# Rebalancing how many expert-row units each stage of a group carries, and where ACT, PE and DVE take them

A Trainium2 kernel in raw Bass, reviewed for correctness before it was run.

## The reference

~~~python
import math
import jax, jax.numpy as jnp
from jax import lax
import numpy as np
D_MODEL = 1024
BATCH = 1
SEQ = 1024
DEPTH = 1
MEM_LEN = 256
MLA_HEADS = 8
QK_NOPE_DIM = 64
QK_ROPE_DIM = 32
V_HEAD_DIM = 64
Q_LORA_RANK = 384
KV_LORA_RANK = 256
MLA_OUT = MLA_HEADS * V_HEAD_DIM
CONV_GROUPS = 8
CONV_DIM = 512
CONV_WIDTH = 3
GROUP_DIM = 64
MIX_WIDTH = MLA_OUT + CONV_DIM
IN_PROJ_COLS = Q_LORA_RANK + KV_LORA_RANK + QK_ROPE_DIM + 3 * CONV_DIM
ROPE_THETA = 10000.0
Q_BLOCK = 128
X_HEADS = 4
X_HEAD_DIM = D_MODEL // X_HEADS
PEER_HEADS = 8
PEER_KEYS = 128
PEER_EXPERTS = PEER_KEYS * PEER_KEYS
PEER_QDIM = 128
PEER_TOPK = 16
PEER_BLOCK = 128
EPS = 1e-6
kernel_name = 'hybrid_mla_shortconv_memxattn_peer'
def rmsnorm(t, g):
    tf = t.astype(jnp.float32)
    tf = tf * lax.rsqrt(jnp.mean(tf * tf, axis=-1, keepdims=True) + EPS)
    return (tf * g.astype(jnp.float32)).astype(t.dtype)
def rope_tables(positions, dim, dtype):
    inv = ROPE_THETA ** (-jnp.arange(0, dim, 2, dtype=jnp.float32) / dim)
    ang = positions.astype(jnp.float32)[..., None] * inv
    return jnp.cos(ang).astype(dtype), jnp.sin(ang).astype(dtype)
def apply_rope(t, cos, sin):
    half = t.shape[-1] // 2
    t1, t2 = t[..., :half], t[..., half:]
    return jnp.concatenate([t1 * cos - t2 * sin, t2 * cos + t1 * sin], axis=-1)
def mla_branch(c_q, c_kv, k_rope_raw, cos, sin, g_q, w_uq, g_kv, w_ukv):
    B, S, _ = c_q.shape
    q = (rmsnorm(c_q, g_q) @ w_uq).reshape(B, S, MLA_HEADS, QK_NOPE_DIM + QK_ROPE_DIM)
    q_nope = q[..., :QK_NOPE_DIM]
    q_rope = apply_rope(q[..., QK_NOPE_DIM:], cos[:, :, None, :], sin[:, :, None, :])
    kv = (rmsnorm(c_kv, g_kv) @ w_ukv).reshape(B, S, MLA_HEADS, QK_NOPE_DIM + V_HEAD_DIM)
    k_nope = kv[..., :QK_NOPE_DIM]
    v = kv[..., QK_NOPE_DIM:]
    k_rope = apply_rope(k_rope_raw, cos, sin)
    scale = 1.0 / math.sqrt(QK_NOPE_DIM + QK_ROPE_DIM)
    kpos = jnp.arange(S)
    def block(i):
        start = i * Q_BLOCK
        qn = lax.dynamic_slice_in_dim(q_nope, start, Q_BLOCK, axis=1)
        qr = lax.dynamic_slice_in_dim(q_rope, start, Q_BLOCK, axis=1)
        s = (jnp.einsum('bqhd,bkhd->bhqk', qn, k_nope)
             + jnp.einsum('bqhd,bkd->bhqk', qr, k_rope)).astype(jnp.float32) * scale
        qpos = start + jnp.arange(Q_BLOCK)
        mask = kpos[None, :] <= qpos[:, None]
        s = jnp.where(mask[None, None], s, -jnp.inf)
        p = jax.nn.softmax(s, axis=-1).astype(v.dtype)
        return jnp.einsum('bhqk,bkhd->bqhd', p, v)
    o = lax.map(block, jnp.arange(S // Q_BLOCK))
    return jnp.transpose(o, (1, 0, 2, 3, 4)).reshape(B, S, MLA_OUT)
def short_conv_branch(gate_b, gate_c, hx, conv_w):
    z = gate_c * hx
    zc = lax.conv_general_dilated(
        z, conv_w[:, None, :].astype(z.dtype), window_strides=(1,),
        padding=[(CONV_WIDTH - 1, 0)], dimension_numbers=('NWC', 'WIO', 'NWC'),
        feature_group_count=CONV_DIM)
    return gate_b * zc
def mixer_block(xn, cos, sin, w_in, g_q, w_uq, g_kv, w_ukv, conv_w, g_out, w_o):
    B, S, _ = xn.shape
    proj = xn @ w_in
    o1 = Q_LORA_RANK
    o2 = o1 + KV_LORA_RANK
    o3 = o2 + QK_ROPE_DIM
    o4 = o3 + CONV_DIM
    o5 = o4 + CONV_DIM
    y_mla = mla_branch(proj[..., :o1], proj[..., o1:o2], proj[..., o2:o3],
                       cos, sin, g_q, w_uq, g_kv, w_ukv)
    y_conv = short_conv_branch(proj[..., o3:o4], proj[..., o4:o5], proj[..., o5:], conv_w)
    y = jnp.concatenate([y_mla, y_conv], axis=-1).reshape(B, S, MIX_WIDTH // GROUP_DIM, GROUP_DIM)
    y = rmsnorm(y, g_out.reshape(MIX_WIDTH // GROUP_DIM, GROUP_DIM)).reshape(B, S, MIX_WIDTH)
    return y @ w_o
def memory_xattn(hn, memn, w_xq, w_xkv, w_xo):
    B, S, D = hn.shape
    M = memn.shape[1]
    q = (hn @ w_xq).reshape(B, S, X_HEADS, X_HEAD_DIM)
    kv = (memn @ w_xkv).reshape(B, M, 2, X_HEADS, X_HEAD_DIM)
    k, v = kv[:, :, 0], kv[:, :, 1]
    s = jnp.einsum('bshd,bmhd->bhsm', q, k).astype(jnp.float32) / math.sqrt(X_HEAD_DIM)
    p = jax.nn.softmax(s, axis=-1).astype(v.dtype)
    o = jnp.einsum('bhsm,bmhd->bshd', p, v).reshape(B, S, D)
    return o @ w_xo
def peer_ffn(hn, w_pq, sub_keys, u_experts, v_experts):
    B, S, D = hn.shape
    T = B * S
    xt = hn.reshape(T, D)
    q = (xt @ w_pq).reshape(T, PEER_HEADS, 2, PEER_QDIM // 2)
    s = jnp.einsum('thcd,hcnd->thcn', q, sub_keys).astype(jnp.float32)
    s_top, i_top = lax.top_k(s, PEER_TOPK)
    cand_s = (s_top[:, :, 0, :, None] + s_top[:, :, 1, None, :]).reshape(T, PEER_HEADS, PEER_TOPK * PEER_TOPK)
    cand_i = (i_top[:, :, 0, :, None] * PEER_KEYS + i_top[:, :, 1, None, :]).reshape(T, PEER_HEADS, PEER_TOPK * PEER_TOPK)
    best_s, best_pos = lax.top_k(cand_s, PEER_TOPK)
    experts = jnp.take_along_axis(cand_i, best_pos, axis=-1)
    gates = jax.nn.softmax(best_s, axis=-1).astype(hn.dtype)
    nb = T // PEER_BLOCK
    def block(args):
        xb, eb, gb = args
        u_sel = jnp.take(u_experts, eb, axis=0)
        a = jax.nn.gelu(jnp.einsum('td,thkd->thk', xb, u_sel)) * gb
        v_sel = jnp.take(v_experts, eb, axis=0)
        return jnp.einsum('thk,thkd->td', a, v_sel)
    out = lax.map(block, (xt.reshape(nb, PEER_BLOCK, D),
                          experts.reshape(nb, PEER_BLOCK, PEER_HEADS, PEER_TOPK),
                          gates.reshape(nb, PEER_BLOCK, PEER_HEADS, PEER_TOPK)))
    return out.reshape(B, S, D)
def setup_inputs(seed: int = 0) -> dict:
    key = jax.random.key(seed)
    ks = iter(jax.random.split(key, 32))
    f32 = jnp.float32
    def nrm(shape, scale):
        return jax.random.normal(next(ks), shape, f32) * scale
    def gain(shape):
        return 1.0 + 0.02 * jax.random.normal(next(ks), shape, f32)
    L = DEPTH
    x = jax.random.normal(next(ks), (BATCH, SEQ, D_MODEL), f32)
    mem = jax.random.normal(next(ks), (BATCH, MEM_LEN, D_MODEL), f32)
    offs = jax.random.randint(next(ks), (BATCH, 1), 0, 1024, dtype=jnp.int32)
    positions = offs + jnp.arange(SEQ, dtype=jnp.int32)[None, :]
    return {
        'x': x,
        'mem': mem,
        'positions': positions,
        'g_mix': gain((L, D_MODEL)),
        'w_in': nrm((L, D_MODEL, IN_PROJ_COLS), D_MODEL ** -0.5),
        'g_q': gain((L, Q_LORA_RANK)),
        'w_uq': nrm((L, Q_LORA_RANK, MLA_HEADS * (QK_NOPE_DIM + QK_ROPE_DIM)), Q_LORA_RANK ** -0.5),
        'g_kv': gain((L, KV_LORA_RANK)),
        'w_ukv': nrm((L, KV_LORA_RANK, MLA_HEADS * (QK_NOPE_DIM + V_HEAD_DIM)), KV_LORA_RANK ** -0.5),
        'conv_w': nrm((L, CONV_WIDTH, CONV_DIM), CONV_WIDTH ** -0.5),
        'g_out': gain((L, MIX_WIDTH)),
        'w_o': nrm((L, MIX_WIDTH, D_MODEL), MIX_WIDTH ** -0.5),
        'g_x': gain((L, D_MODEL)),
        'g_mem': gain((L, D_MODEL)),
        'w_xq': nrm((L, D_MODEL, D_MODEL), D_MODEL ** -0.5),
        'w_xkv': nrm((L, D_MODEL, 2 * D_MODEL), D_MODEL ** -0.5),
        'w_xo': nrm((L, D_MODEL, D_MODEL), D_MODEL ** -0.5),
        'g_ffn': gain((L, D_MODEL)),
        'w_pq': nrm((L, D_MODEL, PEER_HEADS * PEER_QDIM), D_MODEL ** -0.5),
        'sub_keys': nrm((L, PEER_HEADS, 2, PEER_KEYS, PEER_QDIM // 2), (PEER_QDIM // 2) ** -0.5),
        'u_experts': nrm((L, PEER_EXPERTS, D_MODEL), D_MODEL ** -0.5),
        'v_experts': nrm((L, PEER_EXPERTS, D_MODEL), PEER_HEADS ** -0.5),
        'g_final': gain((D_MODEL,)),
    }
def reference(x, mem, positions, g_mix, w_in, g_q, w_uq, g_kv, w_ukv, conv_w, g_out, w_o,
              g_x, g_mem, w_xq, w_xkv, w_xo, g_ffn, w_pq, sub_keys, u_experts, v_experts, g_final):
    cos, sin = rope_tables(positions, QK_ROPE_DIM, x.dtype)
    h = x
    for l in range(DEPTH):
        h = h + mixer_block(rmsnorm(h, g_mix[l]), cos, sin, w_in[l], g_q[l], w_uq[l],
                            g_kv[l], w_ukv[l], conv_w[l], g_out[l], w_o[l])
        h = h + memory_xattn(rmsnorm(h, g_x[l]), rmsnorm(mem, g_mem[l]),
                             w_xq[l], w_xkv[l], w_xo[l])
        h = h + peer_ffn(rmsnorm(h, g_ffn[l]), w_pq[l], sub_keys[l], u_experts[l], v_experts[l])
    return rmsnorm(h, g_final)
_drawn_inputs = setup_inputs
def setup_inputs(seed=0):
    import zlib
    import numpy as np
    out = dict(_drawn_inputs(seed))
    spreads = {}
    factors = {'g_q': 3.173, 'g_out': 2.716, 'g_x': 8.0, 'g_mem': 8.0, 'g_ffn': 22.886, 'g_final': 7.96}
    for name, (base, spread) in spreads.items():
        noise = np.random.default_rng([zlib.crc32(name.encode()), seed]).standard_normal(out[name].shape)
        drawn = base * np.exp(spread * noise) if base else spread * noise
        out[name] = __import__('jax').numpy.asarray(drawn.astype(out[name].dtype))
    for name, factor in factors.items():
        out[name] = (out[name] * factor).astype(out[name].dtype)
    return out
~~~

## The kernel before

This version passed the check below.

Parts that the change does not touch are left out, as marked.

~~~python
import math
from contextlib import ExitStack
import concourse.bass as bass
from concourse import mybir
F32 = mybir.dt.float32
BF16 = mybir.dt.bfloat16
U32 = mybir.dt.uint32
I32 = mybir.dt.int32
ALU = mybir.AluOpType
ACT = mybir.ActivationFunctionType
AX_X = mybir.AxisListType.X
P = 128
SEQ = 1024
D = 1024
KT = D // P
BLOCKS = SEQ // P
MEM = 256
HEADS = 8
NOPE, ROPE, VDIM = 64, 32, 64
HALF = ROPE // 2
QK = NOPE + ROPE
QRANK, KVRANK = 384, 256
QT, KVT = QRANK // P, KVRANK // P
LT = QT + KVT
CONV = 512
TAPS = 3
GROUPS, GDIM = 16, 64
XHEADS, XDIM = 4, 256
PHEADS, PKEYS, PDIM = 8, 128, 64
TOPK = 16
EXPERTS = PHEADS * TOPK
EPS = 1e-6
NEG = -1e30
LOWEST = -3e38
ROUNDER = 1.5 * 2 ** 23
TURN_PARTS = (6.28125, 0.0019350051879882812, 2 * math.pi - 6.28125 - 0.0019350051879882812)
PI_BELOW = 3.1415925
HALFC = 512
HB = 2
NG = BLOCKS // HB
GT = HB * P
HH = HB * HEADS
WRING = 4
HSLOTS = 3
WCHUNK = 2048
RING = 6
RECTS = [(0, 1, 16), (1, 1, 8), (2, 2, 5), (4, 4, 3), (8, 8, 1)]
CAND = sum(ni * nj for _, ni, nj in RECTS)
PAIRS = SEQ * TOPK * PHEADS // P // 2
BLOCK_PAIRS = EXPERTS // 2
RR = 8
OWN, ROWS_A_TURN = 3, 4
DIAGS = 4
HHALF = PHEADS // 2
LEAD = 16
PARTS = [(0, 0, 1), (0, 1, 1), (0, 2, 2), (0, 4, 4)] + [(b, hd, HHALF) for b in range(1, BLOCKS) for hd in (0, HHALF)]
PART_AT = {(b * EXPERTS + hd * TOPK) // 2: n for n, (b, hd, _) in enumerate(PARTS)}
PARTS_BEFORE = [sum(first < b for first, *_ in PARTS) for b in range(BLOCKS + 1)]
ROOM = {"x": 3, "xT": 1, "c": 3, "kr": 1, "gc": 3, "hx": 3, "gb": 3, "q": 1, "kv": 1, "qT": 1, "head": 1, "oT": 1,
        "wo": 3, "hT": 2, "xq": 2, "xs": 1, "pT": 2, "ox": 1, "cb": 2, "nT": 2, "pq": 3, "ps": 1}
FEWER = {"x": 3, "gc": 1, "hx": 1, "gb": 1, "wo": 1, "pT": 1, "nT": 2, "oT": 1, "ps": 1}
FIRST_UNITS = 13
ROOMS = [dict((stage, 0) for stage in ROOM)] + [dict((stage, n - (FEWER.get(stage, 0) if g == 1 else 0)) for stage, n in ROOM.items()) for g in range(1, NG)]
STAGES = [("x", 1), ("xT", 2 * HB), ("c", 3), ("kr", 1), ("gc", 2), ("hx", 2), ("gb", 2), ("q", 2 * HB), ("kv", 2 * HB),
          ("qT", 2 * HB), ("head", HH + 4), ("oT", HB), ("wo", 2 * HB), ("hT", 1), ("xq", 2 * HB), ("xs", 2 * HB), ("pT", 1),
          ("ox", 2 * HB), ("cb", 2 * HB),
          ("nT", 1), ("pq", 4), ("ps", 2 * HB)]
HALVED = ("head", "wo", "pT", "cb", "nT", "pq", "ps")
def halved_pairs():
    pairs, unit = set(), FIRST_UNITS
    for g in range(1, NG):
        for stage, jobs in STAGES:
            n = jobs * ROOMS[g][stage]
            if stage in HALVED:
                pairs.update(range(unit - 1, unit + n - 1))
            unit += n
    return pairs
HALVED_PAIRS = halved_pairs()
ROWS = SEQ * EXPERTS // P
OWNED = [n % ROWS_A_TURN < OWN and not (n // 2 in HALVED_PAIRS and n % 2) for n in range(ROWS)]
OWN_BEFORE = [sum(OWNED[:n]) for n in range(ROWS + 1)]
ADDED_BEFORE = [n - OWN_BEFORE[n] for n in range(ROWS + 1)]
POOL_CONSTS = 23
LATENTS = [(0, 2), (2, 1), (3, 2)]
G_MIX, G_Q, G_KV, G_OUT, G_X, G_MEM = 0, KT, KT + QT, KT + QT + KVT, 2 * KT + QT + KVT, 3 * KT + QT + KVT
G_COLS = 4 * KT + QT + KVT
# ... lines 87 to 100 left out
C_CQ, C_CKVR, C_CONV, C_UQ, C_UKV, C_HEAD, C_O, C_XQ, C_XK, C_XV, C_XO, C_PQ, C_KEYS = 0, 2, 4, 10, 12, 13, 16, 20, 24, 25, 26, 30, 32
CHUNKS = 35
HRING = 4
KEY_PARTS = 2
KEY_CHUNKS = 2 * KEY_PARTS
LATE_XW, LATE_WO, LATE_XQ = 4, 20, 22
LATE_STEPS = [4] * LATE_XW + [1] * (LATE_WO - LATE_XW)
LATE_ENDS = [sum(LATE_STEPS[:f + 1]) for f in range(LATE_WO)]
LATE_AT_TURN = [1, 1, 1, 1, 2, 1, 2, 1, 2, 1, 2, 1] + [2, 2, 2, 1, 1, 1, 1, 0]
# ... lines 110 to 113 left out
def bank_jobs():
# ... lines 115 to 119 left out
    for g in range(NG):
# ... lines 121 to 127 left out
        add("kr", 1, "A")
        add("gc", 2, "A")
        add("ss", 1, "A")
        add("hx", 2, "D")
        add("gb", 2, "D")
        for b in range(HB + 1):
            if b < HB:
# ... lines 135 to 137 left out
            if b:
                some("qT", (2 * b - 2, 2 * b - 1), "A")
                some("kT", (2 * b - 2, 2 * b - 1), "A")
        add("oT", HB, "D")
        if g == 0:
            for stage, at, who in (("wo", (0, 2), "D"), ("hT", (0, 1), "D"), ("xqb", (0, 1), "A"), ("xs", (0, 2), "A"), ("pT", (0, 1), "A"),
                                   ("oxb", (0, 1), "A"), ("cb", (0, 2), "D"), ("hT", (2, 3), "D"), ("nT", (0, 1), "A"),
                                   ("pqb", (0,), "A"), ("ps", (0, 1), "A"), ("xqb", (3,), "A"), ("xs", (1, 3), "A"),
                                   ("pT", (2, 3), "A"), ("oxb", (2, 3), "A"), ("cb", (1, 3), "D"), ("nT", (2, 3), "A"),
                                   ("pqb", (1,), "A"), ("ps", (4, 5), "A"), ("pq", (2, 3), "A"), ("ps", (2, 3, 6, 7), "A")):
                some(stage, at, who)
            continue
        add("wo", 2 * HB, "D")
        add("hT", 2 * HB, "D")
        add("xq", 2 * HB, "A")
        add("xs", 2 * HB, "A")
        add("pT", 2 * HB, "A")
        add("ox", 2 * HB, "A")
        add("cb", 2 * HB, "D")
        add("nT", 2 * HB, "A")
        for j in range(2):
            some("pq", (2 * j, 2 * j + 1), "A")
            some("ps", [4 * b + 2 * j + c for b in range(HB) for c in range(2)], "A")
    return jobs
JOBS = bank_jobs()
JOB = {(part, stage, i): n for n, (part, stage, i, _) in enumerate(JOBS)}
EMPTIER = [who for *_, who in JOBS]
COUNT = [EMPTIER[:n + 1].count(who) for n, who in enumerate(EMPTIER)]
def early(g, c):
    return g == 0 and (C_HEAD <= c < C_O or C_XQ <= c < C_PQ)
def chunk_last_jobs():
    last = []
    for g in range(NG):
        last += [JOB[g, "c", 1]] * 2 + [JOB[g, "kr", 0]] * 2
        for stage in ("gc", "hx", "gb"):
            last += [JOB[g, stage, 1]] * 2
        last += [JOB[g, "q", 2 * HB - 2], JOB[g, "q", 2 * HB - 1], JOB[g, "kv", 2 * HB - 1]]
# ... lines 175 to 187 left out
CHUNK_LAST = chunk_last_jobs()
# ... lines 189 to 195 left out
CHUNK_IN = chunk_arrivals()
# ... lines 197 to 206 left out
TURNS = turn_counts()
KB = 1024
FIRST_BYTE = 16512
LAST_BYTE = 229344
def layer_kernel(nc, w, out):
    ctx = ExitStack()
    with ctx:
# ... lines 214 to 217 left out
        def sem(name):
            return ctx.enter_context(nc.semaphore(name))
        def dram(name, shape):
            return nc.dram_tensor(name, shape, F32, kind="Internal").ap()
# ... lines 222 to 296 left out
        T = own("T", [P, KT, GT])
# ... lines 298 to 335 left out
        ps = ctx.enter_context(nc.psum_tensor("ps", [P, 8, HALFC], F32))
# ... lines 337 to 572 left out
        def _(pool):
# ... lines 574 to 597 left out
            for n in range(BLOCKS * EXPERTS):
# ... lines 599 to 611 left out
                else:
                    pool.wait_ge(ax_set, ADDED_BEFORE[m + 1])
                pool.indirect_dma_start(out=rows[n % RR][:], out_offset=None, in_=w["experts"][:, :],
                                        in_offset=bass.IndirectOffsetOnAxis(ap=idx[:, b % 2, k:k + 1], axis=0))\
                    .then_inc(rows_in[n % RR], 16)
        @block.scalar
        def _(act):
# ... lines 619 to 651 left out
                                           scale=gate[:, b % 2, k:k + 1]).then_inc(av_set, 1)
                            if OWNED[n]:
                                m = OWN_BEFORE[n]
                                if m >= DIAGS:
                                    act.wait_ge(mm_set, m - DIAGS + 1)
                                act.drain()
                                act.activation(diag[:, m % DIAGS, :], ident[:], ACT.Copy,
                                               scale=weight[:, p % 4, r:r + 1]).then_inc(diag_set, 1)
                    if p + 1 in PART_AT:
                        exp_gates(PART_AT[p + 1])
                    yield
            def memory_keys():
                for part in range(KEY_PARTS):
                    filled(act, "m", "kv", 2 * part)
                    act.copy(xkT[:, 4 * part:4 * part + 2, :], bank("m", "kv", 2 * part).rearrange("p (k m) -> p k m", k=2))\
                        .then_inc(act_out, 1)
            def late_out(f):
                act.wait_ge(late_set, f + 1)
                if f < LATE_XW:
                    act.copy(xv[:, f % 2, half_cols(f // 2)], late_bank(f)).then_inc(late_act, 1)
                elif f < LATE_WO:
                    act.copy(late_xw(f), late_bank(f)).then_inc(late_act, 1)
                else:
                    act.copy(T2[:, 0:4, tokens(1)], late_bank(f).rearrange("p (m t) -> p m t", m=4)).then_inc(late_act, 1)
            def enter(g):
                act.wait_ge(x_in, 16 * (g + 1))
                for b in range(HB):
                    act.drain()
                    act.activation((junk if g else first_junk)[:], (xs if g else h)[:, b, :], ACT.Square, accum_out=ss[:, b:b + 1])
                act.drain()
                root(std[:, 0:HB], ss[:, 0:HB], D).then_inc(root_set, 1)
            def front(g, work):
                if g > 1:
                    enter(g)
                if g:
                    take(work, ROOMS[g]["x"])
                    take(work, 2 * HB * ROOMS[g]["xT"])
                for i, (first, n) in enumerate(LATENTS):
                    take(work, ROOMS[g]["c"])
                    filled(act, g, "c", i)
                    two = bank(g, "c", i)[:, 0:n * GT].rearrange("p (m t) -> p m t", m=n)
                    act.activation(sq[:, first:first + n, :], two, ACT.Square).then_inc(sq_set, 1)
                    for m in range(n):
                        ins = act.activation(lat[:, first + m, :], two[:, m, :], ACT.Copy,
                                             scale=gcol[:, G_Q + first + m:G_Q + first + m + 1])
                    ins.then_inc(act_out, 1)
                take(work, ROOMS[g]["kr"])
                filled(act, g, "kr", 0)
                act.copy(krs[:].rearrange("p b r -> p (b r)"), bank(g, "kr", 0)[:, 0:HB * ROPE]).then_inc(act_out, 1)
                for i in range(2):
                    take(work, ROOMS[g]["gc"])
                    filled(act, g, "gc", i)
                    act.copy(gcb[:, 2 * i:2 * i + 2, :].rearrange("p m t -> p (m t)"), bank(g, "gc", i)).then_inc(act_out, 1)
                filled(act, g, "ss", 0)
                both = bank(g, "ss", 0)
                root(std[:, 4:4 + HB], both[:, 0:HB], QRANK, QK, 1)
                root(std[:, 4 + HB:4 + 2 * HB], both[:, HB:2 * HB], KVRANK).then_inc(act_out, 1)
                take(work, 2 * ROOMS[g]["hx"])
                for i in range(2):
                    take(work, ROOMS[g]["gb"])
                    emptied(act, g, "gb", i)
                    act.activation(gsq[:, 2 * i:2 * i + 2, :], T2[:, 4 + 2 * i:6 + 2 * i, :], ACT.Square).then_inc(gsq_set, 1)
                act.wait_ge(latr_set, g + 1)
# ... lines 715 to 751 left out
                def turned(i, part):
                    n, first = key_blocks(g, i) * P, part * HALFC
                    if first >= n:
                        return
                    j, m = g * HH + i, min(n - first, HALFC)
                    act.wait_ge(turn_set, TURNS[j] + part + 1)
                    if i >= 2 and part == 0:
                        act.wait_ge(weigh_set, j - 1)
                    act.copy(probT[:, i % 2, first:first + m], ps[:, 4, 0:m]).then_inc(pt_set, 1)
                def heads_out(half):
                    act.wait_ge(weigh_set, g * HH + 8 * half + 8)
                    act.wait_ge(yc_set, (g + 1) * 4)
                    src = ps[:, 5, :].rearrange("p (q b d) -> p b q d", q=4, b=HB)
                    cols = slice(4 * VDIM * half, 4 * VDIM * (half + 1))
                    act.copy(ot[:, :, cols].rearrange("p b (q d) -> p b q d", q=4), src)
# ... lines 767 to 786 left out
                if g == 0:
                    late_out(LATE_WO - 4)
                    late_out(LATE_WO - 2)
                take(work, HB * ROOMS[g]["oT"])
                def squares(stage, b, col):
                    if (g, stage, b) == (0, "wo", 1):
                        act.wait_ge(late_dve, LATE_WO // 2 + 2)
                    else:
# ... lines 795 to 818 left out
                def scores_out(b, j):
                    for c in range(2):
                        i = 4 * b + 2 * j + c
                        filled(act, g, "ps", i)
                        first = (c * PHEADS + j * 4) * PKEYS
                        act.copy(choice[:, b, first:first + HALFC], bank(g, "ps", i)).then_inc(act_out, 1)
                def block_squares(stage, b, col, dst, times, bias):
                    squares(stage, b, col)
# ... lines 827 to 831 left out
                if g == 0:
                    block_squares("wo", 0, 4, 12, XDIM, 2)
                    for j in range(2):
                        block_out("xqb", 0, j)
                    for n, i in enumerate((0, 2)):
                        cross_exps(i, n)
                    for i in range(2):
                        turned_out("pT", i, T)
                    for j in range(2):
                        block_out("oxb", 0, j)
                    block_squares("wo", 1, 4, 12, XDIM, 2)
                    block_squares("cb", 0, 8, 16, 1.0, 0)
                    for i in range(2):
                        turned_out("nT", i, T)
                    block_queries_out(0)
                    scores_out(0, 0)
                    late_out(LATE_XQ)
                    keep_h(0)
                    block_out("xqb", 1, 1)
                    for n, i in enumerate((1, 3)):
                        cross_exps(i, 2 + n)
                    exp_gates(0)
                    for i in range(2, 4):
                        turned_out("pT", i, T)
                    for j in range(2):
                        block_out("oxb", 1, j)
                    take(work, 6)
                    block_squares("cb", 1, 8, 16, 1.0, 0)
                    take(work, 1)
                    for i in range(2, 4):
                        turned_out("nT", i, T)
                    take(work, 2)
                    block_queries_out(1)
                    act.wait_ge(xv_stored, 16)
                    scores_out(1, 0)
                    enter(1)
                    for i in range(2, 4):
                        take(work, 2)
                        features_out("pq", i)
                    for b in range(HB):
                        scores_out(b, 1)
                    return
                for i in range(2 * HB):
                    take(work, ROOMS[g]["wo"])
                    if i >= HB:
                        squares("wo", i - HB, 4)
                act.drain()
                root(std[:, 12:12 + HB], ss[:, 4:4 + HB], D, XDIM, 2).then_inc(root_set, 1)
                take(work, ROOMS[g]["hT"])
                for i in range(2 * HB):
                    take(work, ROOMS[g]["xq"])
                    features_out("xq", i)
                for i in range(2 * HB):
                    take(work, ROOMS[g]["xs"])
                    cross_exps(i, i)
                take(work, ROOMS[g]["pT"])
                for i in range(2 * HB):
                    turned_out("pT", i, T)
                for i in range(2 * HB):
                    take(work, ROOMS[g]["ox"])
# ... lines 892 to 897 left out
                root(std[:, 16:16 + HB], ss[:, 8:8 + HB], D).then_inc(root_set, 1)
                take(work, ROOMS[g]["nT"])
                for i in range(2 * HB):
                    turned_out("nT", i, T)
                for j in range(2):
                    for i in (2 * j, 2 * j + 1):
# ... lines 904 to 907 left out
                    for b in range(HB):
                        take(work, ROOMS[g]["ps"])
                        scores_out(b, j)
            act.wait_ge(dve_set, 1)
# ... lines 912 to 917 left out
            root(std[:, 20:22], ss[:, 12:14], D).then_inc(root_set, 1)
            enter(0)
            act.wait_ge(angle_set, 1)
            act.activation(sin_t[:], ang[:, 2], ACT.Sin)
# ... lines 922 to 929 left out
        def _(pe):
            def open_bank(part, stage, i):
                n = JOB[part, stage, i]
                if n >= RING:
                    pe.wait_ge(act_out if EMPTIER[n - RING] == "A" else dve_out, COUNT[n - RING])
                return ps[:, n % RING, :]
            def turn(part, stage, i, src, tiles=4, rows=P):
                dst = open_bank(part, stage, i)
# ... lines 938 to 940 left out
            def row_work():
                for p in range(PAIRS + 1):
                    for n in (2 * p - 2, 2 * p - 1):
# ... lines 944 to 952 left out
                        for half in range(2):
                            mm = pe.matmul(ps[:, 6 + half, :], diag[:, m % DIAGS, :], rows[n % RR][:, D + half * HALFC:D + (half + 1) * HALFC],
                                           start=(k == 0), stop=(k == EXPERTS - 2))
                        mm.then_inc(mm_set, 1)
                    yield
            def spaced(work, units, steps):
                at_step = [(u + 1) * steps // units - 1 for u in range(units)]
                def step(n):
                    take(work, at_step.count(n))
# ... lines 962 to 1057 left out
            def front(g, work):
# ... lines 1059 to 1237 left out
                def cross_values(i):
                    chunk_in(pe, chunk_no(g, C_XV))
                    values = chunk(chunk_no(g, C_XV))
                    emptied(pe, g, "pT", 2 * HB - 1)
                    dst = open_bank(g, "ox", i)
                    for m in range(2):
# ... lines 1244 to 1248 left out
                def block_cross_values(b, j):
                    emptied(pe, g, "pT", 2 * b + 1)
                    dst = open_bank(g, "oxb", 2 * b + j)
                    for m in range(4):
# ... lines 1253 to 1255 left out
                    mm.then_inc(bank_set, 1)
                def cross_out(i, units):
                    half, b = i // HB, i % HB
                    if g:
                        emptied(pe, g, "ox", 2 * HB - 1)
                    else:
                        emptied(pe, g, "oxb", 2 * b + 1)
                    project(g, "cb", i, C_XO + 2 * half, T2, b, spaced(work, units, 8))
                def turn_normed(i):
                    bb = g * HB + i // 2
                    pe.wait_ge(hn_set, bb + 1)
                    turn(g, "nT", i, lambda k: hn[:, bb % 3, (4 * (i % 2) + k) * P:(4 * (i % 2) + k + 1) * P])
                def queries(i, units):
                    features(g, "pq", i, [(C_PQ + 3 * (i // 2), (2 * i + m) % 4 * P, HALFC) for m in range(2)],
                             spaced(work, units, 16))
                def block_queries(b, step=None):
                    emptied(pe, g, "nT", 2 * b + 1)
                    dst = open_bank(g, "pqb", b)
                    for m in range(4):
# ... lines 1275 to 1284 left out
                def scores(b, j):
                    keys = chunk(chunk_no(g, C_KEYS))
                    chunk_in(pe, chunk_no(g, C_KEYS))
                    i = 4 * b + 2 * j
                    banks = [open_bank(g, "ps", i + c) for c in range(2)]
                    if g == 0 and j == 0:
                        emptied(pe, g, "pqb", b)
# ... lines 1292 to 1323 left out
                        turn_normed(i)
                    block_queries(0)
                    scores(0, 0)
                    rest_of(late)
                    block_cross_queries(1, 1)
                    for i in (1, 3):
                        cross_scores(i)
                    for i in range(2, 4):
                        turn_cross(i)
                    for j in range(2):
                        block_cross_values(1, j)
                    take(work, 2)
                    for i in (1, 3):
                        cross_out(i, 2)
                    take(work, 1)
                    for i in range(2, 4):
                        turn_normed(i)
                    block_queries(1, spaced(work, 2, 32))
                    scores(1, 0)
                    for i in range(2, 4):
                        queries(i, 2)
                    for b in range(HB):
                        scores(b, 1)
                    return
                take(work, ROOMS[g]["hT"])
                for i in range(2 * HB):
                    turn_stream(i)
                emptied(pe, g, "hT", 2 * HB - 1)
                for i in range(2 * HB):
                    cross_queries(i)
                for i in range(2 * HB):
                    take(work, ROOMS[g]["xs"])
                    cross_scores(i)
                take(work, ROOMS[g]["pT"])
                for i in range(2 * HB):
                    turn_cross(i)
                for i in range(2 * HB):
                    take(work, ROOMS[g]["ox"])
                    cross_values(i)
                for i in range(2 * HB):
                    cross_out(i, ROOMS[g]["cb"])
                take(work, ROOMS[g]["nT"])
                for i in range(2 * HB):
                    turn_normed(i)
                emptied(pe, g, "nT", 2 * HB - 1)
                for j in range(2):
                    for i in (2 * j, 2 * j + 1):
                        queries(i, ROOMS[g]["pq"])
                    for b in range(HB):
                        take(work, ROOMS[g]["ps"])
                        scores(b, j)
            pe.wait_ge(pool_set, POOL_CONSTS)
# ... lines 1376 to 1387 left out
        def _(dve):
            def topk(part):
                b, first_hd, heads = PARTS[part]
                emptied(dve, b // HB, "ps", b % HB * 4 + 2 * (first_hd // HHALF) + 1)
                psc = scores_s[:, b % HB]
                steps_t, picks_t = steps[b % HB][:, first_hd:first_hd + heads], picks[b % HB][:, first_hd:first_hd + heads]
# ... lines 1394 to 1521 left out
            def piece(upto):
                if parts_done[0] < upto and next(chosen, None) == "part":
                    parts_done[0] += 1
            def row_work():
# ... lines 1526 to 1551 left out
            def scale_x(g):
# ... lines 1553 to 1555 left out
                for b in range(HB):
                    dve.tensor_scalar(xs[:, b, :], (xs if g else h)[:, b, :], rinv[:, b:b + 1], None, ALU.mult).then_inc(scaled_set, 1)
            def turned_x(g, i):
                b, q = i // 2, i % 2
# ... lines 1560 to 1564 left out
                    if part == 1:
                        for i in range(2 * HB):
                            turned_x(0, i)
                    filled(dve, "m", "kv", 2 * part + 1)
                    dve.tensor_copy(xkT[:, 4 * part + 2:4 * part + 4, :], bank("m", "kv", 2 * part + 1).rearrange("p (k m) -> p k m", k=2))\
                        .then_inc(dve_out, 1)
            def late_out(f):
                dve.wait_ge(late_set, f + 1)
                if f < LATE_XW:
                    dve.tensor_copy(xv[:, f % 2, half_cols(f // 2)], late_bank(f)).then_inc(late_dve, 1)
                elif f < LATE_WO:
                    dve.tensor_copy(late_xw(f), late_bank(f)).then_inc(late_dve, 1)
                else:
                    dve.tensor_tensor(h[:, 1, half_cols(f - LATE_WO)], h[:, 1, half_cols(f - LATE_WO)], late_bank(f), ALU.add)\
                        .then_inc(late_dve, 1)
            def add_to_h(g, stage, i):
                half, b = i // HB, i % HB
                filled(dve, g, stage, i)
                if g and stage == "wo" and i == 0:
                    dve.wait_ge(stream_in, 16 * g)
                dve.tensor_tensor(h[:, b, half_cols(half)], h[:, b, half_cols(half)], bank(g, stage, i), ALU.add)\
                    .then_inc(dve_out, 1)
            def front(g, work):
                if g:
                    first = min(1, ROOMS[g]["x"])
                    take(work, first)
                    if g > 1:
                        scale_x(g)
                    take(work, ROOMS[g]["x"] - first)
                    for i in range(2 * HB):
                        take(work, ROOMS[g]["xT"])
                        turned_x(g, i)
                take(work, 3 * ROOMS[g]["c"])
                take(work, ROOMS[g]["kr"])
                take(work, 2 * ROOMS[g]["gc"])
                emptied(dve, g, "ss", 0)
                dve.reciprocal(rinv[:, 4:4 + 2 * HB], std[:, 4:4 + 2 * HB]).then_inc(latr_set, 1)
                dve.tensor_copy(z[:, :, 0:2], zt[:])
                for i in range(2):
                    take(work, ROOMS[g]["hx"])
                    filled(dve, g, "hx", i)
                    emptied(dve, g, "gc", i)
                    dve.tensor_tensor(z[:, 2 * i:2 * i + 2, 2:], gcb[:, 2 * i:2 * i + 2, :],
                                      bank(g, "hx", i).rearrange("p (m t) -> p m t", m=2), ALU.mult).then_inc(dve_out, 1)
                dve.drain()
                if g == 0:
                    dve.wait_ge(taps_in, 16 * 3)
                for m in range(4):
                    dve.tensor_scalar(T2[:, 4 + m, :], z[:, m, 0:GT], convw[:, 0, m:m + 1], None, ALU.mult)
                dve.drain()
                for k in (1, 2):
# ... lines 1616 to 1621 left out
                for i in range(2):
                    take(work, ROOMS[g]["gb"])
                    filled(dve, g, "gb", i)
                    dve.tensor_tensor(T2[:, 4 + 2 * i:6 + 2 * i, :], T2[:, 4 + 2 * i:6 + 2 * i, :],
                                      bank(g, "gb", i).rearrange("p (m t) -> p m t", m=2), ALU.mult).then_inc(dve_out, 1)
                def turned_pairs(b):
                    tile = qk[b % 2]
# ... lines 1629 to 1680 left out
                if g == 0:
                    late_out(LATE_WO - 5)
                first = min(1, HB * ROOMS[g]["oT"])
                take(work, first)
                dve.wait_ge(root_set, roots(g, 2))
# ... lines 1686 to 1691 left out
                if g == 0:
                    late_out(LATE_WO - 3)
                take(work, HB * ROOMS[g]["oT"] - first)
                for b in range(HB):
                    filled(dve, g, "oT", b)
                    dve.tensor_tensor(T2[:, 0:4, tokens(b)], bank(g, "oT", b).rearrange("p (k t) -> p k t", k=4),
                                      gains(G_OUT, 4), ALU.mult).then_inc(dve_out, 1)
                if g == 0:
                    late_out(LATE_WO - 1)
                def turned_h(i):
                    b, q = i // 2, i % 2
                    filled(dve, g, "hT", i)
                    if i == 0 and g + 1 < NG:
                        dve.wait_ge(vals_stored, 16 * (g + 1))
                    dve.tensor_tensor(T[:, 4 * q:4 * q + 4, tokens(b)], bank(g, "hT", i).rearrange("p (k t) -> p k t", k=4),
                                      gains(G_X + 4 * q, 4), ALU.mult).then_inc(dve_out, 1)
                def spread(b):
# ... lines 1709 to 1714 left out
                def cross_biggest(i):
# ... lines 1716 to 1720 left out
                    dve.tensor_scalar(xbias[:, b, 2 * half:2 * half + 2], xmx[:, b, 2 * half:2 * half + 2],
                                      rinv[:, 12 + b:13 + b], None, ALU.mult).then_inc(xmax_set, 1)
                def inverse(first, n, root_no):
                    dve.wait_ge(root_set, roots(g, root_no))
# ... lines 1725 to 1730 left out
                if g == 0:
                    for i in (0, 2):
                        add_to_h(g, "wo", i)
                    for i in range(2):
                        turned_h(i)
# ... lines 1736 to 1747 left out
                    while parts_done[0] < 1:
                        piece(1)
                    inverse(13, 1, 4)
                    for i in (1, 3):
                        cross_biggest(i)
                    for _ in range(2):
                        piece(2)
                    spread(1)
                    for _ in range(2):
                        piece(2)
                    for i in (1, 3):
                        for _ in range(3):
                            take(work)
                            piece(2)
                        add_to_h(g, "cb", i)
                    inverse(17, 1, 6)
                    normed(1)
                    take(work, 4)
                    scale_x(1)
                    take(work, 3)
                    return
                for i in range(2 * HB):
                    take(work, ROOMS[g]["wo"])
                    add_to_h(g, "wo", i)
                take(work, ROOMS[g]["hT"])
                for i in range(2 * HB):
                    turned_h(i)
                inverse(12, HB, 3)
                take(work, 2 * HB * ROOMS[g]["xq"])
                for i in range(2 * HB):
                    take(work, ROOMS[g]["xs"])
                    cross_biggest(i)
                    if i > HB:
                        spread(i - HB - 1)
                first = min(1, ROOMS[g]["pT"] - 1)
                take(work, first)
                spread(HB - 1)
                take(work, ROOMS[g]["pT"] - first)
                take(work, 2 * HB * ROOMS[g]["ox"])
                for i in range(2 * HB):
                    take(work, ROOMS[g]["cb"])
                    add_to_h(g, "cb", i)
                first = min(1, ROOMS[g]["nT"])
                take(work, first)
                inverse(16, HB, 4)
                for b in range(HB):
                    normed(b)
                take(work, ROOMS[g]["nT"] - first)
                take(work, 4 * ROOMS[g]["pq"])
                take(work, 2 * HB * ROOMS[g]["ps"])
            dve.memset(eps[:, 0:1], EPS)
            dve.memset(eps[:, 1:2], QK * EPS)
# ... lines 1800 to 1809 left out
            dve.drain()
            dve.tensor_scalar(a[1], a[1], ROUNDER, None, ALU.subtract)
            dve.drain()
            for part in TURN_PARTS:
                dve.scalar_tensor_tensor(out=a[0], in0=a[1], scalar=-part, in1=a[0], op0=ALU.mult, op1=ALU.add)
                dve.drain()
            dve.tensor_scalar(a[2], a[0], PI_BELOW, -PI_BELOW, ALU.min, ALU.max)
            dve.drain()
            dve.scalar_tensor_tensor(out=a[3], in0=a[2], scalar=-1.0, in1=a[2], op0=ALU.mult, op1=ALU.max)
# ... lines 1819 to 1823 left out
            for m in range(2):
                dve.tensor_scalar(mems[:, m, :], memx[:, m, :], rinv[:, 20 + m:21 + m], None, ALU.mult).then_inc(scaled_set, 1)
            for i in range(4):
                m, q = i // 2, i % 2
# ... lines 1828 to 1840 left out
def kernel(**inputs):
# ... lines 1842 to 1847 left out
    at = np.cumsum([0, QRANK, KVRANK + ROPE, CONV, CONV, CONV])
    gate_b, gate_c, hx = (w_in[:, at[i]:at[i + 1]] for i in (2, 3, 4))
    arrays = {
        "x": one["x"], "mem": one["mem"],
        "pos": one["positions"].reshape(BLOCKS, P).T,
        "inv_freq": (np.float32(10000.0) ** (-np.arange(0, ROPE, 2, dtype=np.float32) / np.float32(ROPE)))[None],
        "gcol": np.concatenate([one[k].reshape(-1, P).T for k in ("g_mix", "g_q", "g_kv", "g_out", "g_x", "g_mem")], 1),
        "g_ffn": one["g_ffn"][None], "g_final": g["g_final"][None],
        "conv_w": one["conv_w"].reshape(1, TAPS * CONV),
        "w_cq": _chunks(w_in[:, at[0]:at[1]], 1, QRANK),
        "w_ckvr": _chunks(w_in[:, at[1]:at[2]], 1, KVRANK + ROPE),
        "w_conv": np.concatenate([_chunks(m, 1, CONV) for m in (gate_c, hx, gate_b)]),
        "w_uq": one["w_uq"].reshape(QT, P, 2, QRANK).transpose(2, 1, 0, 3).reshape(2, P, QT * QRANK),
        "w_ukv": one["w_ukv"].reshape(KVT, P, D).transpose(1, 0, 2).reshape(1, P, KVT * D),
# ... lines 1862 to 1871 left out
    w = {k: nc.dram_tensor("in_" + k, a.shape, mybir.dt.from_np(a.dtype), kind="ExternalInput").ap() for k, a in arrays.items()}
    for name in ("cross_a", "cross_b"):
        w[name] = nc.dram_tensor(name, [4, P, WCHUNK], F32, kind="Internal").ap()
    out = nc.dram_tensor("out", [1, SEQ, D], F32, kind="ExternalOutput").ap()
# ... lines 1876 to 1878 left out
~~~

## The change

Gather, dot and weighted-add work for the PEER experts runs as a background stream, and each engine advances it by a set number of units inside every stage of the next group's dense work. The change gives group 1 back its two units in the `nT` stage, so that engines waiting on the normed-state turn have row work to do. It also moves single units in the `x`, `hT` and first-group `nT` stages to points where an engine would otherwise wait for another. No arithmetic changes; the ownership and halving tables follow from `ROOMS`.

~~~diff
--- before.py
+++ after.py
@@ -57,9 +57,9 @@
 PART_AT = {(b * EXPERTS + hd * TOPK) // 2: n for n, (b, hd, _) in enumerate(PARTS)}
 PARTS_BEFORE = [sum(first < b for first, *_ in PARTS) for b in range(BLOCKS + 1)]
 ROOM = {"x": 3, "xT": 1, "c": 3, "kr": 1, "gc": 3, "hx": 3, "gb": 3, "q": 1, "kv": 1, "qT": 1, "head": 1, "oT": 1,
         "wo": 3, "hT": 2, "xq": 2, "xs": 1, "pT": 2, "ox": 1, "cb": 2, "nT": 2, "pq": 3, "ps": 1}
-FEWER = {"x": 3, "gc": 1, "hx": 1, "gb": 1, "wo": 1, "pT": 1, "nT": 2, "oT": 1, "ps": 1}
+FEWER = {"x": 3, "gc": 1, "hx": 1, "gb": 1, "wo": 1, "pT": 1, "oT": 1, "ps": 1}
 FIRST_UNITS = 13
 ROOMS = [dict((stage, 0) for stage in ROOM)] + [dict((stage, n - (FEWER.get(stage, 0) if g == 1 else 0)) for stage, n in ROOM.items()) for g in range(1, NG)]
 STAGES = [("x", 1), ("xT", 2 * HB), ("c", 3), ("kr", 1), ("gc", 2), ("hx", 2), ("gb", 2), ("q", 2 * HB), ("kv", 2 * HB),
           ("qT", 2 * HB), ("head", HH + 4), ("oT", HB), ("wo", 2 * HB), ("hT", 1), ("xq", 2 * HB), ("xs", 2 * HB), ("pT", 1),
@@ -672,20 +672,22 @@
                 elif f < LATE_WO:
                     act.copy(late_xw(f), late_bank(f)).then_inc(late_act, 1)
                 else:
                     act.copy(T2[:, 0:4, tokens(1)], late_bank(f).rearrange("p (m t) -> p m t", m=4)).then_inc(late_act, 1)
-            def enter(g):
+            def enter(g, work=None, units=0):
                 act.wait_ge(x_in, 16 * (g + 1))
                 for b in range(HB):
                     act.drain()
                     act.activation((junk if g else first_junk)[:], (xs if g else h)[:, b, :], ACT.Square, accum_out=ss[:, b:b + 1])
+                take(work, units)
                 act.drain()
                 root(std[:, 0:HB], ss[:, 0:HB], D).then_inc(root_set, 1)
             def front(g, work):
+                first = min(1, ROOMS[g]["x"])
                 if g > 1:
-                    enter(g)
+                    enter(g, work, first)
                 if g:
-                    take(work, ROOMS[g]["x"])
+                    take(work, ROOMS[g]["x"] - (first if g > 1 else 0))
                     take(work, 2 * HB * ROOMS[g]["xT"])
                 for i, (first, n) in enumerate(LATENTS):
                     take(work, ROOMS[g]["c"])
                     filled(act, g, "c", i)
@@ -856,12 +858,11 @@
                     for j in range(2):
                         block_out("oxb", 1, j)
                     take(work, 6)
                     block_squares("cb", 1, 8, 16, 1.0, 0)
-                    take(work, 1)
                     for i in range(2, 4):
                         turned_out("nT", i, T)
-                    take(work, 2)
+                    take(work, 3)
                     block_queries_out(1)
                     act.wait_ge(xv_stored, 16)
                     scores_out(1, 0)
                     enter(1)
@@ -1344,11 +1345,12 @@
                         queries(i, 2)
                     for b in range(HB):
                         scores(b, 1)
                     return
-                take(work, ROOMS[g]["hT"])
+                take(work, ROOMS[g]["hT"] - 1)
                 for i in range(2 * HB):
                     turn_stream(i)
+                take(work, 1)
                 emptied(pe, g, "hT", 2 * HB - 1)
                 for i in range(2 * HB):
                     cross_queries(i)
                 for i in range(2 * HB):
@@ -1585,9 +1587,9 @@
                 dve.tensor_tensor(h[:, b, half_cols(half)], h[:, b, half_cols(half)], bank(g, stage, i), ALU.add)\
                     .then_inc(dve_out, 1)
             def front(g, work):
                 if g:
-                    first = min(1, ROOMS[g]["x"])
+                    first = min(2, ROOMS[g]["x"])
                     take(work, first)
                     if g > 1:
                         scale_x(g)
                     take(work, ROOMS[g]["x"] - first)
@@ -1768,11 +1770,12 @@
                     return
                 for i in range(2 * HB):
                     take(work, ROOMS[g]["wo"])
                     add_to_h(g, "wo", i)
-                take(work, ROOMS[g]["hT"])
+                take(work, ROOMS[g]["hT"] - 1)
                 for i in range(2 * HB):
                     turned_h(i)
+                take(work, 1)
                 inverse(12, HB, 3)
                 take(work, 2 * HB * ROOMS[g]["xq"])
                 for i in range(2 * HB):
                     take(work, ROOMS[g]["xs"])
~~~

## The check

The check is the build for the chip, then a run in the instruction-level simulator with its race detector on. The run must end, and the outputs must be finite and agree with the reference within bounds. The ways it can end:

A. it passes
B. a data race: two accesses to the same memory (SBUF, PSUM or DRAM) that nothing orders, a PSUM bank conflict among them
C. a semaphore race: a wait that different increments can meet, or an increment or clear that is not ordered with a wait and can change what the wait sees
D. deadlock or hang: instructions wait on each other for ever, whether the build finds the cycle, the simulator stops, or the run times out
E. NaN or inf turns up in an output or on the way
F. wrong values: finite, but they differ from the reference by more than the check allows
G. a read of memory that was never written or still holds another tile's data, or an access out of bounds
H. the build refuses the kernel: no space, an operand or instruction that the hardware rules do not allow, or a check of the builder such as low-precision accumulation
I. the chip stops the program with an error

## The review, before the run

**Totals per engine.** Here the totals agree across ACT, PE and DVE.
- Group 0, ACT: 6+3+2+2 = 13, formerly 6+1+2+2+2.
- `x` for g>1, ACT: one unit inside `enter`, then two. DVE: two, then one. For g=1 `ROOMS` gives 0.
- `hT`, PE and DVE: 1+1. ACT keeps 2.

These are safe. `enter(1)` passes `units=0`, so `work=None` should never be advanced. The later `for i, (first, n)` rebinds `first` only after its last use.

**Moved units.**
- Group 0: PE's unit before `turn_normed` handles pair 5, because PE works on `2 * p - 2`. ACT has finished pair 5 in its first six units, so emptying `nT` before pair 6 closes no cycle.
- `hT`: PE's first unit needs the pair ACT finished in `wo`. Its second needs ACT's first `hT` unit, which needs only DVE dots issued before `turned_h` and matmuls that PE took in earlier units. Safe.
- `x`: DVE's second unit may need ACT's weights for the first, and ACT now takes that one before `root`. `root` still follows `act.drain()`, so `ss` is ordered. Safe unless row work writes `ss` or `junk`. The units there are pairs 120 and 247, which are no block boundary.

**Tables.** `HALVED_PAIRS`, `OWNED` and the prefix counts are rebuilt from `ROOMS`. Rows k=0 and k=126 stay owned because both are even with `n % 4 < 3`, so matmul `start`/`stop` still land. Banks 6 and 7 stay separate from the ring of six. Block ends at pairs 128, 192, 256 and 320 move by two units but stay in `c` or `wo`. No operand shape, dtype or tile changes.

**Least trusted: the end of group 1, against DVE's top-k.** A full group has 127 units.
- `FEWER` removed 22 from group 1 before. It now removes 20, so group 1 goes from 105 to 107 units.
- With 13 first units, `nT` now takes units 107–108 and the first two `pq` jobs take 109–114.
- ACT therefore reaches `scores_out(0, 0)` after 114 units, having run pairs 0–113. Before, it got there after 112 units, with pairs 0–111.

Block 2 begins at pair 128 in `PART_AT`. `LEAD = 16` appears to be how many pairs ahead DVE begins a part, which gives pair 112. `topk` opens with `emptied(dve, b // HB, "ps", ...)`, so its first piece waits for ACT's `scores_out(0, 0)` of group 1.

The old count fits exactly: ACT needs dots only through pair 111, and DVE blocks at pair 112. With the new count:
1. DVE blocks at pair 112, waiting for ACT to empty `ps`.
2. ACT still has units for pairs 112 and 113 before that point, and they need DVE's dots.
3. DVE is one in-order queue and cannot issue the dots behind the wait.

Running the piece after pair 112's dots does not help, because pair 113 is still missing. This is a cycle DVE → ACT → DVE. PE stops with them, since its scores need `pq` emptied by ACT.

Groups 2 and 3 keep slack. Their first scores come after 238 and 365 units, and DVE's lead points are pairs 240 and 368.

**What is unproved.** DVE's `row_work` body is not shown. If it compares strictly and runs the piece after the dots, the first wait falls after pair 113's dots, and 114 units just fit. If `LEAD` serves another purpose, nothing breaks. The exact fit of the old 112 to 128−16 suggests a bound that was already met.

**Races, values, NaN.** Every moved unit keeps its own semaphore waits. Changing row ownership alters only the summation order.

Chances: A 34%, B 4%, C 1%, D 56%, E 1%, F 2%, G 1%, H 1%, I 0%.

Forecast: D.

## The result

The version deadlocked.

~~~text
DeadlockException: Deadlock detected!
simulate(): machine quiescent with 18 timeline(s) still parked — deadlock:
  core 0 I-14719: parked on DeviceAcquire { device: Engine { engine: PE, component: WAIT_STAGE }, role: OTHER, parts: DeviceParts { mask: 65535, mode: 0 } }
  core 0 I-14719: parked on SemWait { wait: SyncWait { sync_type: semaphore, id: 185, ant_name: Some("diag_set"), wait_mode: sem_ge_imm, wait_value: Some(147), wait_reg: None }, receive_overhead_ns: 29 }
  core 0 I-14720: parked on DeviceAcquire { device: Engine { engine: PE, component: WAIT_STAGE }, role: OTHER, parts: DeviceParts { mask: 65535, mode: 0 } }
  core 0 I-14723: parked on DeviceAcquire { device: Engine { engine: PE, component: WAIT_STAGE }, role: OTHER, parts: DeviceParts { mask: 65535, mode: 0 } }
  core 0 I-1574: parked on SemWait { wait: SyncWait { sync_type: semaphore, id: 184, ant_name: Some("ax_set"), wait_mode: sem_ge_imm, wait_value: Some(78), wait_reg: None }, receive_overhead_ns: 8 }
  core 0 I-20378: parked on SemWait { wait: SyncWait { sync_type: semaphore, id: 135, ant_name: Some("act_out"), wait_mode: sem_ge_imm, wait_value: Some(107), wait_reg: None }, receive_overhead_ns: 7 }
  core 0 I-20379: parked on DeviceAcquire { device: Engine { engine: DVE, component: WAIT_STAGE }, role: OTHER, parts: DeviceParts { mask: 65535, mode: 0 } }
  core 0 I-20380: parked on DeviceAcquire { device: Engine { engine: DVE, component: WAIT_STAGE }, role: OTHER, parts: DeviceParts { mask: 65535, mode: 0 } }
  core 0 I-20381: parked on DeviceAcquire { device: Engine { engine: DVE, component: WAIT_STAGE }, role: OTHER, parts: DeviceParts { mask: 65535, mode: 0 } }
  core 0 I-20382: parked on DeviceAcquire { device: Engine { engine: DVE, component: WAIT_STAGE }, role: OTHER, parts: DeviceParts { mask: 65535, mode: 0 } }
  core 0 I-379: parked on SemWait { wait: SyncWait { sync_type: semaphore, id: 134, ant_name: Some("bank_set"), wait_mode: sem_ge_imm, wait_value: Some(163), wait_reg: None }, receive_overhead_ns: 0 }
  core 0 I-6625: parked on SemWait { wait: SyncWait { sync_type: semaphore, id: 182, ant_name: Some("dot_set"), wait_mode: sem_ge_imm, wait_value: Some(225), wait_reg: None }, receive_overhead_ns: 8 }
  core 0 I-6626: parked on DeviceAcquire { device: Engine { engine: Activation, component: WAIT_STAGE }, role: OTHER, parts: DeviceParts { mask: 65535, mode: 0 } }
  Core 0: ACT waits for DVE, DVE waits for ACT.
[cut]
~~~

## The repair

A later version passed the same check. Against the failing version:

~~~diff
--- before.py
+++ after.py
@@ -52,19 +52,19 @@
 OWN, ROWS_A_TURN = 3, 4
 DIAGS = 4
 HHALF = PHEADS // 2
 LEAD = 16
 PARTS = [(0, 0, 1), (0, 1, 1), (0, 2, 2), (0, 4, 4)] + [(b, hd, HHALF) for b in range(1, BLOCKS) for hd in (0, HHALF)]
 PART_AT = {(b * EXPERTS + hd * TOPK) // 2: n for n, (b, hd, _) in enumerate(PARTS)}
 PARTS_BEFORE = [sum(first < b for first, *_ in PARTS) for b in range(BLOCKS + 1)]
 ROOM = {"x": 3, "xT": 1, "c": 3, "kr": 1, "gc": 3, "hx": 3, "gb": 3, "q": 1, "kv": 1, "qT": 1, "head": 1, "oT": 1,
         "wo": 3, "hT": 2, "xq": 2, "xs": 1, "pT": 2, "ox": 1, "cb": 2, "nT": 2, "pq": 3, "ps": 1}
-FEWER = {"x": 3, "gc": 1, "hx": 1, "gb": 1, "wo": 1, "pT": 1, "oT": 1, "ps": 1}
+FEWER = {"x": 3, "gc": 1, "hx": 1, "gb": 1, "wo": 1, "kr": 1, "hT": 1, "pT": 1, "oT": 1, "ps": 1}
 FIRST_UNITS = 13
 ROOMS = [dict((stage, 0) for stage in ROOM)] + [dict((stage, n - (FEWER.get(stage, 0) if g == 1 else 0)) for stage, n in ROOM.items()) for g in range(1, NG)]
 STAGES = [("x", 1), ("xT", 2 * HB), ("c", 3), ("kr", 1), ("gc", 2), ("hx", 2), ("gb", 2), ("q", 2 * HB), ("kv", 2 * HB),
           ("qT", 2 * HB), ("head", HH + 4), ("oT", HB), ("wo", 2 * HB), ("hT", 1), ("xq", 2 * HB), ("xs", 2 * HB), ("pT", 1),
           ("ox", 2 * HB), ("cb", 2 * HB),
           ("nT", 1), ("pq", 4), ("ps", 2 * HB)]
 HALVED = ("head", "wo", "pT", "cb", "nT", "pq", "ps")
 def halved_pairs():
     pairs, unit = set(), FIRST_UNITS
~~~

## Why

**The fault.** Deleting `"nT": 2` from `FEWER` gives group 1 two more units before its first scores. `LEAD` and the part boundaries stay where they were.

**Unit count for group 1 in the failing version**
- The `xT` to `qT` stages hold 4+9+1+4+4+4+4+4+4 = 38 units, and `head` adds 20.
- `wo`, `hT`, `xq` and `xs` add 8+2+8+4.
- `pT`, `ox`, `cb` and `nT` add 1+4+8+2. The sum up to the end of `nT` is 95.
- With `FIRST_UNITS = 13` that makes 108 units before `pq`. The first two `pq` jobs take three each, so ACT reaches `scores_out(0, 0)` after 114 units, pairs 0 to 113.
- In the old version the count was 112, pairs 0 to 111.

**Matching the message**
- Pairs 0 to 111 are rows 0 to 223. ACT's wait for `dot_set` 225 is the first dot of pair 112, at one increment per row.
- Rows 0 to 223 hold 168 rows with `n % 4 < 3`. An even halved pair loses its odd row.
- The even halved pairs below 112 number ten in `head` (50–69), four in `wo` (70–77), pair 92, four in `cb` (97–104), pair 106 and pairs 108 and 110. That is 22, so `OWN_BEFORE[224]` is 146.
- Row 224 is owned, so PE's wait for `diag_set` 147 is that same row. `ADDED_BEFORE[224]` is 78, the count in the `ax_set` wait, so the row gathers are held up at the same place.

**The cycle, in code order**
1. In DVE's stream, the `topk` for part `(2, 0, 4)` precedes the dots of pair 112, which is 128 − `LEAD`. It opens with `emptied(dve, b // HB, "ps", ...)`, a wait on `act_out` for bank job `ps` 1 of group 1.
2. In ACT's stream, the unit for pair 112 precedes `scores_out(0, 0)`. That function issues the copy with `.then_inc(act_out, 1)` which empties `ps` 1.
3. ACT waits for DVE's dot of row 224. DVE holds it behind its `act_out` wait.
4. DVE waits for ACT's copy. ACT holds it behind its `dot_set` wait.

PE is parked because ACT never writes the diagonal for row 224.

**The repair.** It puts `"kr": 1` and `"hT": 1` into `FEWER`. Group 1 returns to 105 units, and ACT reaches its first scores after 112. Every dot needed until then comes before DVE's wait. This removes the cycle itself and does not merely hide it, but leaves no slack: 113 units would already include row 224 (not run). Groups 2 and 3 reach their first scores after 236 and 363 units, against 240 and 368.

**Lines with nothing to do with it.** The repaired version keeps `nT` at two units and passes. It also keeps the split of `enter`, the split of `hT` on PE and DVE, the moved units of group 0 and DVE's `min(2, ...)`. So neither the `nT` units as such nor the moves are at fault; the total before the scores is.

**Not settled.** The value 107 cannot be counted, because parts of `bank_jobs` are left out. DVE's `row_work` body is also left out, so its place at pair 112 is inferred from `LEAD` and from `dot_set` stopping short of 225. The `bank_set` 163 waiter is not traced.

## On a chip

Yes, the kernel would hang on a chip, because each engine's wait stands ahead of the increment the other needs. The Trainium skill's PSUM page says that the ScalarE and VectorE queues are strict FIFO, and its page on debugging hangs names unsatisfiable semaphore waits as a cause of kernel hangs. No chip run is shown.

## The review in hindsight

The forecast and the cause were right. The deciding step was to compare a unit total with a pair index: 13 + 95 + 6 = 114 units before `scores_out(0, 0)`, against 128 − 16 = 112. The remark that the old total met the bound exactly turned a plausible suspicion into the likely answer.

The doubt it kept open, "If it compares strictly and runs the piece after the dots", is settled by the message. `dot_set` never reached 225, so DVE blocked before the first dot of pair 112.

One detail was wrong. The review wrote "PE stops with them, since its scores need `pq` emptied by ACT". PE is parked earlier, on `diag_set` 147, inside row work. Two printed lines show this: ACT writes the diagonal in its row unit before `.then_inc(diag_set, 1)`, and PE takes row units inside `queries(i, ROOMS[g]["pq"])` ahead of `scores(0, 0)`. PE's row 224 therefore stalls before group 1's scores. The verdict does not depend on it.

## What to carry to other kernels

When background work is spread over stages by a table, add up the units each engine takes before every point that another engine waits for. Compare that sum with the index at which the other engine starts waiting. Equal totals across engines do not prove safety: here the printed counts agreed, and two extra units ahead of one hand-over closed a cycle. A passing version may have no slack, so work out the margin before adding units, and if there is none, take as many away earlier and add up again.
